# A change to a kernel

A Trainium2 kernel in raw Bass. Each change is traced through the code before it is run; then its result is given, and at the end why.

## The inputs

From the reference program:

~~~python
D_MODEL = 1024
BATCH = 1
SEQ = 512
DEPTH = 2
PLE_DIM = 256
A_HEADS = 8
A_HEAD_DIM = 64
IDX_HEADS = 4
IDX_DIM = 64
TOPK_MAX = 256
B_HEADS = 8
B_NOPE = 64
B_ROPE = 32
B_V = 64
Q_LORA = 384
KV_LORA = 256
C_CH = 512
CONV_W = 31
N_BRANCH = 3
BRANCH_W = 512
FF = (8 * D_MODEL + 3 * 256 - 1) // (3 * 256) * 256
ROPE_THETA = 10000.0
Q_BLOCK = 128
LN_EPS = 1e-5
RMS_EPS = 1e-6
ALPHA = (2 * DEPTH) ** 0.25
OUT_SCALE = (8 * DEPTH) ** -0.25
IN_SIZES = (A_HEADS * A_HEAD_DIM, A_HEAD_DIM, A_HEAD_DIM,
            IDX_HEADS * IDX_DIM, IDX_DIM, IDX_HEADS,
            Q_LORA, KV_LORA, B_ROPE,
            2 * C_CH,
            N_BRANCH * D_MODEL)
IN_SPLITS = tuple(int(v) for v in np.cumsum(IN_SIZES)[:-1])
N_IN = int(sum(IN_SIZES))
kernel_name = "hybrid_dsa_mla_conformer_deepnorm"
_drawn_inputs = setup_inputs
def setup_inputs(seed: int = 0) -> dict:
    key = jax.random.key(seed)
    ks = jax.random.split(key, 24)
    f32 = jnp.float32
    nrm = lambda k, shp, sc: jax.random.normal(k, shp, f32) * sc
    L, D = DEPTH, D_MODEL
    offset = jax.random.randint(ks[2], (BATCH, 1), 0, SEQ, dtype=jnp.int32)
    return {
        "x": nrm(ks[0], (BATCH, SEQ, D), 1.0),
        "p": nrm(ks[1], (DEPTH, BATCH, SEQ, PLE_DIM), 1.0),
        "positions": offset + jnp.arange(SEQ, dtype=jnp.int32)[None, :],
        "w_in": nrm(ks[3], (L, D, N_IN), D ** -0.5),
        "b_gate": nrm(ks[4], (L, N_BRANCH, D), 0.02),
        "q_norm_g": 1.0 + nrm(ks[5], (L, Q_LORA), 0.02),
        "w_uq": nrm(ks[6], (L, Q_LORA, B_HEADS * (B_NOPE + B_ROPE)), Q_LORA ** -0.5),
        "kv_norm_g": 1.0 + nrm(ks[7], (L, KV_LORA), 0.02),
        "w_ukv": nrm(ks[8], (L, KV_LORA, B_HEADS * (B_NOPE + B_V)), KV_LORA ** -0.5),
        "conv_w": nrm(ks[9], (L, CONV_W, C_CH), CONV_W ** -0.5),
        "conv_b": nrm(ks[10], (L, C_CH), 0.02),
        "conv_ln_g": 1.0 + nrm(ks[11], (L, C_CH), 0.02),
        "conv_ln_b": nrm(ks[12], (L, C_CH), 0.02),
        "w_branch": nrm(ks[13], (L, N_BRANCH, BRANCH_W, D), BRANCH_W ** -0.5 * OUT_SCALE),
        "w_out": nrm(ks[14], (L, D, D), D ** -0.5 * OUT_SCALE),
        "ln1_g": 1.0 + nrm(ks[15], (L, D), 0.02),
        "ln1_b": nrm(ks[16], (L, D), 0.02),
        "w_ffn_in": nrm(ks[17], (L, D, 2 * FF), D ** -0.5),
        "w_ffn_out": nrm(ks[18], (L, FF, D), FF ** -0.5 * OUT_SCALE),
        "w_ple_gate": nrm(ks[19], (L, D, D), D ** -0.5),
        "w_ple_proj": nrm(ks[20], (L, PLE_DIM, D), PLE_DIM ** -0.5 * OUT_SCALE),
        "ln2_g": 1.0 + nrm(ks[21], (L, D), 0.02),
        "ln2_b": nrm(ks[22], (L, D), 0.02),
    }
def setup_inputs(seed=0):
    import zlib
    import numpy as np
    out = dict(_drawn_inputs(seed))
    spreads = {}
    factors = {'b_gate': 8.0,
     'q_norm_g': 8.0,
     'w_uq': 3.286,
     'kv_norm_g': 8.0,
     'conv_b': 8.0,
     'conv_ln_g': 8.0,
     'conv_ln_b': 8.0}
    for name, (base, spread) in spreads.items():
        noise = np.random.default_rng([zlib.crc32(name.encode()), seed]).standard_normal(out[name].shape)
        drawn = base * np.exp(spread * noise) if base else spread * noise
        out[name] = __import__('jax').numpy.asarray(drawn.astype(out[name].dtype))
    for name, factor in factors.items():
        out[name] = (out[name] * factor).astype(out[name].dtype)
    return out
~~~

## The kernel

This version passes the check below. Parts that the changes do not touch are left out, as marked.

~~~python
from contextlib import ExitStack
import numpy as np
import concourse.bass as bass
from concourse import mybir
ALU = mybir.AluOpType
ACT = mybir.ActivationFunctionType
F32 = mybir.dt.float32
F32R = mybir.dt.float32r
I32 = mybir.dt.int32
P = 128
D = 1024
S = 512
L = 2
NT = S // P
DK = D // P
# ... lines 16 to 25 left out
FK = FF // P
# ... lines 27 to 37 left out
C_CKV = C_CQ + QL
C_KR = C_CKV + KVL
# ... lines 40 to 45 left out
TOKEN_GROUPS = [("idx", 452, 2, 4), ("cq", 416, 2, 4), ("ckv", 256, 4, 2), ("qa", 512, 2, 4)]
# ... lines 47 to 54 left out
T_BR = T_GATE + GATES
T_OUT = T_BR + 12
T_PP = T_OUT + DK
T_R = T_PP + 4
NR, NG = 2, DK // 2
NS = NG + FK - NR
T_S = T_R + 2 * NR
# ... lines 62 to 65 left out
TILE = 1024
LEAD = 3
WS = 4
# ... lines 69 to 98 left out
SELECT_LATE = SELECT[6 * SELECT_FRONT:]
# ... lines 100 to 169 left out
RING = 2 * WS
KH = DK // 2
FFN_UNITS = []
for _j in range(NS):
    FFN_UNITS += [("a11", _j), ("s3", _j)] + ([("s4", _j - 1)] if _j else [])
    FFN_UNITS += [("s2", _j), ("a12", _j), ("a22", _j), ("s1", _j)]
FFN_UNITS.append(("s4", NS - 1))
UNIT_AT = {u: i for i, u in enumerate(FFN_UNITS)}
NU = len(FFN_UNITS)
LOW_UNITS = [u for u in FFN_UNITS if u[0] not in ("a11", "a12", "a22")]
LOW_UNIT_AT = {u: i for i, u in enumerate(LOW_UNITS)}
NLOW = len(LOW_UNITS)
PRODUCT = {"a11": ("x", 0, 0), "a12": ("x", KH, 0), "s4": ("x", KH, HALF), "s1": ("t", 0, 0), "s3": ("t", 1, 0),
           "s2": ("t", 2, 0), "a22": ("t", 3, 0)}
A_BANK, E_BANK, B_BANK, G_BANK, S1_BANK, S2_BANK, S4_BANK = (0, 1), 2, 3, 4, 5, 6, 7
R_BANKS = ((2, 3), (1, 4))
T3, T2, T4, T1 = 1, 2, 3, 0
# ... lines 187 to 198 stand in the diff
        if kind not in ("a11", "a12", "a22"):
            dve.append((i - 4 + 0.5, ("low", i)))
    for j in range(NS):
        at = {kind: UNIT_AT[(kind, j)] for kind in PRODUCT}
        late = 1 if j < NG else 0
        act += [(at["a11"] + 1, ("m1", j)), (at["s3"] + 1, ("m7", j)), (at["s2"] + 1, ("u2", j)),
                (at["a12"] + 2 + late, ("th first", j)), (at["s4"] + 1, ("th second", j))]
        if j >= NG:
# ... lines 207 to 218 stand in the diff
def raw_count(t):
    if t < T_S + 4:
        return t // 2 + 1
    if t < T_FO:
        return T_S // 2 + (t - T_S) // 4 + 1
    return T_S // 2 + NS // 2 + (t - T_FO) // 2 + 1
# ... lines 225 to 246 left out
        self.engine, self.semaphore, self.base, self.n = engine, semaphore, 0, 0
# ... lines 248 to 252 left out
    def wait(self, back=0):
# ... lines 254 to 256 left out
def build(nc, x_t, ple_t, pos, freq, weights, params, out):
    with ExitStack() as ctx:
# ... lines 259 to 261 left out
        def sem(name):
            return ctx.enter_context(nc.semaphore(name))
        xh = sb("xh", 0, [P, DK, S], F32R)
        xl = sb("xl", 16384, [P, DK, S], F32R)
        wraw = sb("wraw", 32768, [P, 2, TILE])
        wh = sb("wh", 40960, [P, WS, TILE], F32R)
        wl = sb("wl", 57344, [P, WS, TILE], F32R)
# ... lines 269 to 354 left out
        psum = ctx.enter_context(nc.psum_tensor("banks", [P, 8, 512], F32))
        raw_loaded = [sem("raw_loaded0"), sem("raw_loaded1")]
        hi_ready, lo_ready, tile_used = sem("hi_ready"), sem("lo_ready"), sem("tile_used")
# ... lines 358 to 393 left out
            sem("z_ready"), sem("x_high"), sem("x_ready"), sem("z_full"))
        mean_copied, scale_copied, centered_out, scaled_out = (
            sem("mean_copied"), sem("scale_copied"), sem("centered_out"), sem("scaled_out"))
        p_high, p_low, pp_out, gated, h_done, ffn_th, ffn_s, ffn_high = (
            sem("p_high"), sem("p_low"), sem("pp_out"), sem("gated"), sem("h_done"), sem("ffn_th"), sem("ffn_s"),
# ... lines 399 to 404 stand in the diff
        sum1, sum3, sum2, sum4 = sem("sum1"), sem("sum3"), sem("sum2"), sem("sum4")
        m1_copied, m7_copied, u2_copied = sem("m1_copied"), sem("m7_copied"), sem("u2_copied")
        c11_ready, c21_ready, c22_ready = sem("c11_ready"), sem("c21_ready"), sem("c22_ready")
        th_first, th_second, product_first, product_second, high_first, high_second = (
            sem("th_first"), sem("th_second"), sem("product_first"), sem("product_second"), sem("high_first"),
# ... lines 410 to 422 left out
        def raw_tile(j, c):
            return wraw2[c][:] if j % 2 else wraw[:, c, :]
        def raw_unit(kind, j):
# ... lines 426 to 428 left out
                return raw_tile(j, 1)[:, 0:HT] if kind == "a11" else raw_tile(j, 1)[:, HT:TILE]
            if kind == "s3":
                return ring(wl_raw, UNIT_AT[("s3", j)])
            return psum[:, {"s1": S1_BANK, "s2": S2_BANK, "s4": S4_BANK}[kind], :]
# ... lines 433 to 439 left out
        def _(sp):
            for t in range(2):
                sp.dma_start(wraw[:, t, :], weights[t]).then_inc(raw_loaded[t], 16)
                for j in range(2 * t, DK if t else 2):
                    sp.dma_start(u[:, j], x_t[:, j]).then_inc(x_loaded[j], 16)
            sp.wait_ge(first_low, 1)
            def load(t, tile):
                sp.wait_ge(lo_ready, tile - 1)
                sp.dma_start(wraw[:, t, :], weights[bass.ds(tile, 1)].rearrange("a p n -> (a p) n")).then_inc(
# ... lines 449 to 454 stand in the diff
                first = layer * TILES
                with sp.Fori(first // 2 + (layer == 0), (first + T_S) // 2 + 1) as m:
                    for t in range(2):
                        load(t, m * 2 + t)
                for j in range(1, NS + 1):
                    for c in range(2):
                        load_block(j, c, layer, first + T_S + 2 * j + c)
                with sp.Fori((first + T_S) // 2 + NS + 1, (first + TILES) // 2) as m:
                    for t in range(2):
                        load(t, m * 2 + t)
            for k, j in enumerate(OUT_ORDER):
                sp.wait_ge(z_full, k + 1)
                sp.dma_start(out[:, j], u[:, j]).then_inc(out_stored, 16)
            sp.wait_ge(out_stored, 16 * DK)
        @block.gpsimd
        def _(pool):
# ... lines 471 to 481 left out
            def low(t, first):
                pool.wait_ge(hi_ready, first + (t + 1))
                nc.gpsimd.tensor_tensor(wl[:, t % WS, :], wraw[:, t % 2, :], wh[:, t % WS, :].bitcast(F32),
                                        ALU.subtract).then_inc(lo_ready, 1)
            pool.wait_ge(hi_ready, 1)
            nc.gpsimd.tensor_tensor(wl[:, 0, FIRST:TILE], wraw[:, 0, FIRST:TILE], wh[:, 0, FIRST:TILE].bitcast(F32),
                                    ALU.subtract).then_inc(lo_ready, 1)
            for k in range(1, WS):
                low(k, 0)
            def tiles(layer, a, b):
                with pool.Fori(layer * TILES // WS + a // WS, layer * TILES // WS + b // WS) as i:
                    for k in range(WS):
                        low(k, i * WS)
            def tap(layer, k):
                product, acc, h, w = yb[:, 2], yb[:, 3], hconv[:, 0, k:k + S], column("cw", k)
# ... lines 497 to 502 left out
                nc.gpsimd.tensor_scalar(product, h, w, None, ALU.mult).then_inc(product_ready, 1)
                pool.wait_ge(product_ready, at)
                nc.gpsimd.tensor_tensor(acc, acc, product, ALU.add).then_inc(tapped, 1)
            def add_blocks(total, block, layer, j, ready, base, done):
                pool.wait_ge(ready, base + (j + 1))
# ... lines 508 to 510 left out
            for layer in range(L):
                first = layer * TILES
                pool.sem_inc(passed, 1)
                tiles(layer, WS if layer == 0 else 0, T_GATE)
                for t in range(T_GATE, T_OUT):
# ... lines 516 to 518 left out
                    if t in V_LOW_AT:
                        n = V_LOW_AT[t]
                        pool.wait_ge(v_high, layer * BH + (n + 1))
                        nc.gpsimd.tensor_tensor(ukv_r[:, :, n * P + BN:n * P + P], ukv[:, :, n * P + BN:n * P + P],
                                                ukv_r[:, :, n * P:n * P + BN].bitcast(F32),
                                                ALU.subtract).then_inc(v_low, 1)
# ... lines 525 to 530 left out
                    if t == KA_LOW_AT:
                        pool.wait_ge(ka_high, layer + 1)
                        nc.gpsimd.tensor_tensor(ka_l[:], ka_t[:], ka_h[:].bitcast(F32),
                                                ALU.subtract).then_inc(ka_ready, 1)
                        pool.wait_ge(va_high, layer + 1)
                        nc.gpsimd.tensor_tensor(idx_r[:, :, G_VA:G_VA + AD], h_idx[:, :, G_VA:G_VA + AD],
                                                idx_r[:, :, G_VA - AD:G_VA].bitcast(F32),
                                                ALU.subtract).then_inc(va_low, 1)
# ... lines 539 to 541 left out
                    if t == T_BR + 1:
                        for c in range(4):
                            pool.wait_ge(y_high, layer * 12 + (c + 1))
                            nc.gpsimd.tensor_tensor(yl[1][:, c], yb[:, c], yh[1][:, c].bitcast(F32),
                                                    ALU.subtract).then_inc(yb_low, 1)
                    if t == T_BR + 3:
# ... lines 548 to 559 stand in the diff
            pool.wait_ge(u_ready, L * 16 + 2)
            pool.wait_ge(mean_copied, 1)
            for j in POOL_OUT:
                nc.gpsimd.tensor_tensor(u[:, j], u[:, j], sq[1][:, 0], ALU.subtract).then_inc(centered_out, 1)
            pool.wait_ge(scale_copied, 1)
# ... lines 565 to 571 left out
        for g, (name, ncol, nk, tiles) in enumerate(TOKEN_GROUPS):
            col[g] = sum(n for gg, (nm, n, _, _) in enumerate(TOKEN_GROUPS) if gg < g and nm == name)
            for k in range(tiles):
# ... lines 575 to 580 left out
        def _(act):
            act.dma_start(posi, pos).then_inc(tables_in, 16)
            act.dma_start(rope_tmp[:, 0, 0:48], freq).then_inc(tables_in, 16)
            for s in (ssq_ready, warmed):
                act.sem_inc(s, START)
# ... lines 586 to 588 left out
            def high(t, first):
                act.wait_ge(tile_used, first + (max(t - WS + 1, 0) + START))
                act.wait_ge(raw_loaded[t % 2], 16 * (first // TILES * RAWS + raw_count(t)))
                nc.scalar.activation(wh[:, t % WS, :], wraw[:, t % 2, :], ACT.Copy).then_inc(hi_ready, 1)
            def gate(t, first, bank, dst, bias, done):
                act.wait_ge(tile_used, first + (t + 1 + START))
                nc.scalar.activation(dst, psum[:, bank, :], ACT.Tanh, scale=0.5, bias=bias).then_inc(done, 1)
            def attention(layer, first):
                units, turns = layer * UNITS, layer * TURNS
                def arrived(kind, n, part=""):
                    act.wait_ge(turned, turns + (TURN_AT[(kind, n, part)] + 1))
# ... lines 600 to 699 left out
            def input_high(j):
                act.wait_ge(x_loaded[j], 16)
                nc.scalar.activation(xh[:, j], u[:, j], ACT.Copy).then_inc(x_high, 1)
            act.wait_ge(raw_loaded[0], 16)
            nc.scalar.activation(wh[:, 0, 0:FIRST], wraw[:, 0, 0:FIRST], ACT.Copy).then_inc(first_high, 1)
            input_high(0)
            nc.scalar.activation(wh[:, 0, FIRST:TILE], wraw[:, 0, FIRST:TILE], ACT.Copy).then_inc(hi_ready, 1)
# ... lines 707 to 714 left out
            for layer in range(L):
                first = layer * TILES
                for kind, n in FRONT:
                    if kind == "first half":
                        continue
                    if kind == "tile":
# ... lines 721 to 732 left out
                        if n in tile_group:
                            g, k = tile_group[n]
                            name, ncol, _, tiles = TOKEN_GROUPS[g]
# ... lines 736 to 810 left out
                act.wait_ge(tile_used, first + (T_OUT + START))
# ... lines 812 to 834 left out
                for j in range(DK):
                    norm_high(layer, 0, j)
                    if j % 2 == 0:
                        embedding_out(j // 2)
                        if j < 6:
                            high(T_PP + j // 2 + 1 + LEAD, first)
                def ffn(what, n):
                    at = layer * NS
                    used = layer * NU + 1
                    if what == "high":
                        kind, j = FFN_UNITS[n]
                        if n < RING:
                            act.wait_ge(tile_used, first + (T_R + n // 2 + 1 + START))
                        else:
                            act.wait_ge(unit_used, used + (n - RING))
                        if kind in ("a11", "a12", "a22"):
                            c = 0 if kind == "a12" else 1
                            if j % 2:
                                act.wait_ge(raw2_loaded[c], 16 * (layer * NS // 2 + (j + 1) // 2))
                            else:
# ... lines 855 to 860 stand in the diff
                        if n == 0:
                            act.sem_inc(hi_ready, 2 * NS)
                        high_tile(T_FO + n)
                    elif what == "t high":
                        act.wait_ge(t_made, layer * T_MADE[T1] + T_MADE[n])
                        nc.scalar.activation(t_hi[:, n], t_raw[:, n], ACT.Copy,
                                             scale=-1.0 if n in (T2, T4) else 1.0).then_inc(t_high, 1)
                    elif what == "bias":
                        act.wait_ge(x_ready, layer * 16 + (DK + n + 1))
                        act.wait_ge(t_made, layer * T_MADE[T1] + T_MADE[T1])
                        nc.scalar.activation(u[:, n], u[:, n], ACT.Identity, bias=column("l1b", n)).then_inc(x_raw, 1)
                    elif what == "gate":
                        gate(T_R + 2 * n, first, R_BANKS[n][0], th[:, n, :], 0.0, ffn_th)
                    elif what == "hidden high":
                        act.wait_ge(ffn_s, layer * NR + (n + 1))
                        nc.scalar.activation(hh[:, n, :], th[:, n, :], ACT.Copy, scale=0.5).then_inc(ffn_high, 1)
                    elif what == "m1":
                        act.wait_ge(unit_used, used + UNIT_AT[("a11", n)])
# ... lines 879 to 886 left out
                    elif what == "u2":
                        act.wait_ge(unit_used, used + UNIT_AT[("s2", n)])
# ... lines 889 to 896 left out
                    elif what == "th second" and n < NG:
                        act.wait_ge(c22_ready, at + (n + 1))
                        act.wait_ge(unit_used, used + UNIT_AT[("s4", n)])
# ... lines 900 to 903 left out
                        if n == NG:
                            act.wait_ge(h_done, layer * FK + NR)
                        nc.scalar.activation(th_half[0], psum[:, G_BANK, 0:HALF], ACT.Tanh,
                                             scale=0.5).then_inc(th_first, 1)
                    elif what == "high first":
# ... lines 909 to 914 stand in the diff
                        act.wait_ge(unit_used, used + UNIT_AT[("s4", n)])
                        nc.scalar.activation(th_half[1], psum[:, A_BANK[n % 2], 0:HALF], ACT.Tanh,
                                             scale=0.5).then_inc(th_second, 1)
                    elif what == "high second":
                        act.wait_ge(product_second, at + (n + 1))
                        nc.scalar.activation(hh[:, n - NG + NR, HALF:S], psum[:, A_BANK[n % 2], 0:HALF], ACT.Copy,
                                             scale=-0.5).then_inc(high_second, 1)
                def high_tile(t):
                    act.wait_ge(raw_loaded[t % 2], 16 * (layer * RAWS + raw_count(t)))
                    nc.scalar.activation(wh[:, t % WS, :], wraw[:, t % 2, :], ACT.Copy).then_inc(hi_ready, 1)
                high(T_R + LEAD, first)
                for _, (what, n) in FFN_ACT:
                    ffn(what, n)
                for k in range(PARTS * DK):
                    if k == 0:
                        ffn("tile", LEAD)
                    elif T_FO + k + LEAD < TILES or layer < L - 1:
                        high(T_FO + k + LEAD, first)
# ... lines 933 to 955 left out
        def _(pe):
            def three(out, wh_, wl_, xh_, xl_, start, stop, onto=False):
                nc.tensor.matmul(out, wh_, xh_, start=start, stop=False, skip_group_check=onto)
                nc.tensor.matmul(out, wh_, xl_, start=False, stop=False, skip_group_check=onto)
# ... lines 960 to 968 stand in the diff
                for c, bank in enumerate(outs):
                    for k in ks:
                        if ready is not None and c == 0:
                            ready(k)
                        last = three(psum[:, bank, :], h[:, k, c * P:c * P + P], lw[:, k, c * P:c * P + P],
                                     src_h[:, k], src_l[:, k], k == 0, k == nk - 1)
                if ks[-1] == nk - 1:
                    last.then_inc(tile_used, 1)
            def group(t, layer, first):
                g, part = tile_group[t]
                name, ncol, nk, tiles = TOKEN_GROUPS[g]
# ... lines 980 to 991 left out
                src_h, src_l, k0 = (xh, xl, 0) if g < 4 else (ch, cl, 0 if name == "uq" else 3)
# ... lines 993 to 1036 left out
            def attention(layer, first):
# ... lines 1038 to 1082 left out
                def value(hd):
# ... lines 1084 to 1092 left out
                    high, low = pt_h[hd % 2], pt_l
# ... lines 1094 to 1179 left out
            pe.sem_inc(tile_used, START)
# ... lines 1181 to 1183 left out
            pe.sem_inc(passed, 1)
            for layer in range(L):
# ... lines 1186 to 1202 left out
                pe.sem_inc(passed, 1)
# ... lines 1204 to 1226 left out
                def side_by_side(t, bank, src_h, src_l, ready):
                    for c in range(2):
                        arrived(t + c, first)
                    for kk in range(DK):
                        ready(kk)
                        cols = slice(kk * P, kk * P + P)
                        for c in range(2):
                            last = three(psum[:, bank + c, :], wh[:, (t + c) % WS, cols], wl[:, (t + c) % WS, cols],
                                         src_h[:, kk], src_l[:, kk], kk == 0, kk == DK - 1)
                            if kk == DK - 1:
                                last.then_inc(tile_used, 1)
                for k in range(DK):
                    if k < 2:
                        if k == 0:
                            pe.wait_ge(u_ready, layer * 16 + 2)
                            side_by_side(T_OUT, 2, mh, ml, merged_block)
                        continue
                    pe.wait_ge(u_ready, layer * 16 + (k + 1))
                    project(T_OUT + k, first, mh, ml, DK, [2 + k % 2])
# ... lines 1246 to 1249 left out
                    for c in range(2):
                        embedding(q, c, layer, first)
                def x_block(kk):
                    pe.wait_ge(x_ready, layer * 16 + (DK + kk + 1))
# ... lines 1254 to 1260 stand in the diff
                    source, k0, token = PRODUCT[kind]
                    if kind in ("a12", "a22"):
                        arrived(T_S + 2 * j + (kind == "a22"), first)
                    elif kind == "a11":
# ... lines 1265 to 1269 left out
                    if kind == "a11" and j == 1:
                        pe.wait_ge(ffn_s, layer * NR + NR)
                    elif kind == "a11" and j >= NG + 2:
                        pe.wait_ge(h_done, layer * FK + (NR + j - 2 - NG + 1))
                    elif kind == "a11" and j >= 2:
# ... lines 1275 to 1306 left out
                pe.sem_inc(tile_used, 2 * NS)
                for j in range(DK):
                    pe.wait_ge(u_ready, layer * 16 + (DK + j + 1))
                    if j < 2:
                        pe.wait_ge((c21_ready, c11_ready)[j], layer * NS + NS)
# ... lines 1312 to 1320 left out
        def _(dve):
# ... lines 1322 to 1338 left out
            dve.sem_inc(u_ready, 2)
            dve.wait_ge(first_high, 1)
            v.tensor_tensor(wl[:, 0, 0:FIRST], wraw[:, 0, 0:FIRST], wh[:, 0, 0:FIRST].bitcast(F32),
                            ALU.subtract).then_inc(first_low, 1)
            for j in range(DK):
                dve.wait_ge(x_high, j + 1)
                v.tensor_tensor(xl[:, j], u[:, j], xh[:, j].bitcast(F32), ALU.subtract).then_inc(x_ready, 1)
# ... lines 1346 to 1380 left out
            def select(step, back):
# ... lines 1382 to 1386 left out
                dve.sem_inc(passed, 1)
# ... lines 1388 to 1395 left out
            def attention(layer, last_conv_input):
                units, turns = layer * UNITS, layer * TURNS
                acc = psum[:, 5, :]
                def mask(n):
# ... lines 1400 to 1408 left out
                    dve.sem_inc(passed, 1)
# ... lines 1410 to 1416 left out
                def turned_lows(n):
# ... lines 1418 to 1422 left out
                    v.tensor_tensor(turned_blocks(pt_l, n), src, turned_blocks(pt_h[n // NT % 2], n).bitcast(F32),
                                    ALU.subtract).then_inc(prob_low, 1)
# ... lines 1425 to 1448 left out
                def lows(kind, which):
# ... lines 1450 to 1461 left out
                    if mixer == "A":
                        v.tensor_tensor(q_h[AD:P, n % 2, :], psum[0:AD, bank, :], q_h[0:AD, n % 2, :].bitcast(F32),
                                        ALU.subtract)
                        v.tensor_tensor(q_l[0:AD, n % 2, :], psum[AD:P, bank, :], q_l[AD:P, n % 2, :].bitcast(F32),
                                        ALU.subtract).then_inc(qk_low, 1)
                        return
                    rows, hi, lo = (BQ, q_h, q_l) if part == "q" else (BN, k_h, k_l)
                    v.tensor_tensor(lo[0:rows, n % 2, :], psum[0:rows, bank, :], hi[0:rows, n % 2, :].bitcast(F32),
                                    ALU.subtract).then_inc(qk_low, 1)
                    if part == "k" and n == 0:
                        dve.wait_ge(v_high, layer * BH + 1)
                        v.tensor_tensor(ukv_r[:, :, BN:P], ukv[:, :, BN:P], ukv_r[:, :, 0:BN].bitcast(F32),
                                        ALU.subtract).then_inc(v_first, 1)
# ... lines 1475 to 1481 left out
                for slot in range(UNITS + NORM_LAG):
# ... lines 1483 to 1488 left out
                    late = SELECT_LATE[k:k + 2] if k >= 0 else []
# ... lines 1490 to 1506 left out
            def norm(layer, n, start, tile):
# ... lines 1508 to 1568 left out
                v.tensor_tensor(var4, by_square[:, 0:NT], scale4, ALU.subtract).then_inc(var_ready, 1)
# ... lines 1570 to 1584 left out
                for j in range(DK + 1):
# ... lines 1586 to 1595 left out
                    if 0 <= i < DK and not last:
                        dve.wait_ge(x_high, x0 + (DK + i + 1))
                        v.scalar_tensor_tensor(xl[:, i], u[:, i], column(b, i), xh[:, i].bitcast(F32), ALU.add,
                                               ALU.subtract).then_inc(x_ready, 1)
            dve.sem_inc(passed, 1)
            for layer in range(L):
# ... lines 1602 to 1634 left out
                def c_lows(n):
                    dve.wait_ge(scratch_act, layer * SCRATCH + (n + 1))
                    v.scalar_tensor_tensor(cl[:, n - 4], psum[:, n % 4, :], column("gq", n - 4),
                                           ch[:, n - 4].bitcast(F32), ALU.mult, ALU.subtract).then_inc(c_low, 1)
# ... lines 1639 to 1680 left out
                dve.sem_inc(passed, 1)
# ... lines 1682 to 1688 left out
                for c in range(4):
                    dve.wait_ge(y_high, layer * 12 + (5 + c))
                    v.tensor_tensor(yl[0][:, c], ya[:, c], yh[0][:, c].bitcast(F32), ALU.subtract).then_inc(y_low, 1)
                def branch(q):
# ... lines 1693 to 1709 left out
                    if br == 2:
                        for c in range(2):
                            n = 2 * pair + c
                            dve.wait_ge(merged_high, layer * DK + (n + 1))
                            v.scalar_tensor_tensor(ml[:, n], gb[:, n], 0.5, mh[:, n].bitcast(F32), ALU.mult,
                                                   ALU.subtract).then_inc(merged_low, 1)
# ... lines 1716 to 1720 left out
                def swish(j):
# ... lines 1722 to 1725 left out
                    if j >= 1:
                        dve.wait_ge(y_high, layer * 12 + (8 + j))
                        v.scalar_tensor_tensor(yl[2][:, j - 1], conv(j - 1), 0.5,
                                               yh[2][:, j - 1].bitcast(F32), ALU.mult, ALU.subtract).then_inc(y_low, 1)
# ... lines 1730 to 1743 left out
                v.tensor_tensor(pl[:], praw[:], ph[:].bitcast(F32), ALU.subtract).then_inc(p_low, 1)
                steps.stage(layer * V_LAYER + VS_LN1)
                def residual(j):
                    if j < DK:
                        dve.wait_ge(scaled, layer * DK + (j + 1))
                        v.scalar_tensor_tensor(u[:, j], xl[:, j].bitcast(F32), ALPHA, psum[:, 4 + j % 4, :], ALU.mult,
                                               ALU.add).then_inc(residual_ready, 1)
                norm(layer, 0, residual, lambda j: T_OUT + j)
# ... lines 1752 to 1754 left out
                made = layer * T_MADE[T1]
                dve.wait_ge(z_ready, layer * 16 + DK)
                dve.wait_ge(pp_out, layer * DK + DK)
                def ffn(what, n):
                    at = layer * NS
                    used = layer * NU + 1
                    if what == "low":
                        kind, j = FFN_UNITS[n]
# ... lines 1763 to 1768 stand in the diff
                                                   u[:, k, last_half], ALU.add, ALU.subtract).then_inc(t_made, 1)
                    elif what == "t" and n == T2:
                        dve.wait_ge(t_made, made + T_MADE[T3])
                        for k in range(KH):
                            v.scalar_tensor_tensor(t_raw[:, T2, k], u[:, k, first_half], column("l1b", k),
                                                   t_raw[:, T3, k], ALU.add, ALU.add).then_inc(t_made, 1)
                    elif what == "t" and n == T4:
                        dve.wait_ge(t_made, made + T_MADE[T2])
                        for k in range(KH):
                            v.scalar_tensor_tensor(t_raw[:, T4, k], u[:, KH + k, first_half], column("l1b", KH + k),
                                                   t_raw[:, T2, k], ALU.add, ALU.subtract).then_inc(t_made, 1)
                    elif what == "t" and n == T1:
                        v.tensor_tensor(t_raw[:, T1], u[:, 0:KH, first_half], u[:, 0:KH, last_half],
                                        ALU.subtract).then_inc(t_made, 1)
                    elif what == "t low":
                        dve.wait_ge(t_high, layer * 4 + (T_ORDER.index(n) + 1))
                        if n in (T1, T3):
                            ins = v.tensor_tensor(t_lo[:, n], t_raw[:, n], t_hi[:, n].bitcast(F32), ALU.subtract)
# ... lines 1787 to 1790 left out
                    elif what == "hidden":
# ... lines 1792 to 1795 left out
                        dve.wait_ge(tile_used, first + (T_R + 2 * n + 2 + START))
                        v.tensor_tensor(tc, tc, psum[:, R_BANKS[n][1], :], ALU.mult).then_inc(ffn_s, 1)
                    elif what == "hidden low":
                        dve.wait_ge(ffn_high, layer * NR + (n + 1))
                        v.scalar_tensor_tensor(hl[:, n, :], th[:, n, :], 0.5, hh[:, n, :].bitcast(F32), ALU.mult,
                                               ALU.subtract).then_inc(h_done, 1)
                    elif what == "sum3":
                        i, j = UNIT_AT[("s3", n)], n
                        for c in range(2):
                            if j % 2:
                                dve.wait_ge(raw2_loaded[c], 16 * (layer * NS // 2 + (j + 1) // 2))
                            else:
                                dve.wait_ge(raw_loaded[c], 16 * (layer * RAWS + raw_count(T_S + 2 * j + c)))
                        if i < RING:
                            dve.wait_ge(tile_used, first + (T_R + i // 2 + 1 + START))
                        else:
                            dve.wait_ge(unit_used, used + (i - RING))
                        v.tensor_tensor(raw_unit("s3", j), raw_unit("a11", j), raw_unit("a21", j),
                                        ALU.add).then_inc(sum3, 1)
                    elif what == "sum1":
                        if n >= 1:
                            dve.wait_ge(unit_low, layer * NLOW + (LOW_UNIT_AT[("s1", n - 1)] + 1))
                        v.tensor_tensor(raw_unit("s1", n), raw_unit("a22", n), raw_unit("a21", n),
                                        ALU.add).then_inc(sum1, 1)
                    elif what == "sum2":
                        dve.wait_ge(sum1, at + (n + 1))
                        if n >= 1:
                            dve.wait_ge(unit_low, layer * NLOW + (LOW_UNIT_AT[("s2", n - 1)] + 1))
                            dve.wait_ge(sum4, at + n)
                        v.tensor_tensor(raw_unit("s2", n), raw_unit("s1", n), raw_unit("a11", n),
                                        ALU.add).then_inc(sum2, 1)
                    elif what == "sum4":
                        dve.wait_ge(sum2, at + (n + 1))
                        if n >= 1:
                            dve.wait_ge(unit_low, layer * NLOW + (LOW_UNIT_AT[("s4", n - 1)] + 1))
                        v.tensor_tensor(raw_unit("s4", n), raw_unit("s2", n), raw_unit("a12", n),
                                        ALU.add).then_inc(sum4, 1)
# ... lines 1833 to 1840 left out
                    elif what == "c21":
                        dve.wait_ge(unit_used, used + UNIT_AT[("a22", n)])
                        dve.wait_ge(u2_copied, at + (n + 1))
                        if n < NG:
                            v.scalar_tensor_tensor(psum[:, G_BANK, HALF:S], psum[:, E_BANK, 0:HALF], -1.0, u2[:],
                                                   ALU.mult, ALU.subtract).then_inc(c21_ready, 1)
# ... lines 1847 to 1851 left out
                    elif what == "c22":
                        dve.wait_ge(unit_used, used + UNIT_AT[("s1", n)])
                        dve.wait_ge(m7_copied, at + (n + 1))
                        if n < NG:
                            v.scalar_tensor_tensor(psum[:, A_BANK[n % 2], HALF:S], psum[:, A_BANK[n % 2], 0:HALF], -1.0,
                                                   m7[:], ALU.mult, ALU.subtract).then_inc(c22_ready, 1)
# ... lines 1858 to 1867 left out
                    elif what in ("low first", "low second") and n < NG:
                        c = int(what == "low second")
# ... lines 1870 to 1878 left out
                    elif what in ("product first", "product second"):
                        c = int(what == "product second")
                        g = psum[:, A_BANK[n % 2] if c else G_BANK, 0:HALF]
                        dve.wait_ge((th_first, th_second)[c], at + (n + 1))
                        steps.done(v.scalar_tensor_tensor(g, th_half[c], 1.0, g, ALU.add, ALU.mult))
                        steps.wait()
                        dve.wait_ge((c21_ready, c22_ready)[c], at + (n + 1))
                        v.tensor_tensor(g, g, up_half[c], ALU.mult).then_inc((product_first, product_second)[c], 1)
                    elif what == "low first":
# ... lines 1888 to 1893 stand in the diff
                    elif what == "low second":
                        dve.wait_ge(high_second, layer * (NS - NG) + (n - NG + 1))
                        k = n - NG + NR
                        v.scalar_tensor_tensor(hl[:, k, HALF:S], psum[:, A_BANK[n % 2], 0:HALF], -0.5,
                                               hh[:, k, HALF:S].bitcast(F32), ALU.mult, ALU.subtract).then_inc(h_done, 1)
                for _, (what, n) in FFN_DVE:
# ... lines 1900 to 1904 left out
def padded(tiles):
    return np.concatenate([tiles, np.zeros(tiles.shape[:2] + (TILE - tiles.shape[2],), tiles.dtype)], axis=2)
def token_tiles(w, ncol, nk):
    k = w.shape[0] // P
    rows = np.zeros((k // nk, P, nk, TILE // nk), w.dtype)
    rows[:, :, :, 0:ncol] = w.reshape(k // nk, nk, P, ncol).transpose(0, 2, 1, 3)
    return rows.reshape(k // nk, P, TILE)
# ... lines 1912 to 1914 left out
def weight_tiles(w_in, w_uq, w_ukv, w_branch, w_out, w_ffn_in, w_ffn_out, w_ple_gate, w_ple_proj):
# ... lines 1916 to 1919 left out
    tiles = [token_tiles(idx, 452, 2), token_tiles(cq, 416, 2), token_tiles(cols(C_CKV, C_KR), 256, 4),
# ... lines 1921 to 1941 left out
        (a11, a12), (a21, a22) = [np.split(block, 2, axis=2) for block in pair]
# ... lines 1943 to 1948 left out
    return np.concatenate(tiles, axis=0)
_OUT = (P, DK, S)
def kernel(x, p, positions, w_in, b_gate, q_norm_g, w_uq, kv_norm_g, w_ukv, conv_w, conv_b, conv_ln_g, conv_ln_b,
# ... lines 1952 to 1960 left out
    tiles = np.concatenate([weight_tiles(*[w[i] for w in ws]) for i in range(L)], axis=0)
# ... lines 1962 to 1979 left out
    args = [nc.dram_tensor(n, a.shape, mybir.dt.from_np(a.dtype), kind="ExternalInput").ap()
            for n, a in arrays.items()]
    args.append(nc.dram_tensor("out", _OUT, F32, kind="ExternalOutput").ap())
# ... lines 1983 to 1986 left out
~~~

## The check

Each version is built for the chip and then run in the instruction-level simulator with its race detector on. The run must end, and the outputs must be finite and agree with the reference within bounds. A version can fail by a data race, a semaphore race, a deadlock, NaN or inf, wrong values, a read of memory that it has not written, or a refusal by the build. The simulator fills memory that was never written with NaN and refuses most reads of bytes that still belong to an earlier tile. The race detector takes semaphore waits and drains, with what follows from them, as order. Queue order serves between TensorE's matmuls and transposes, except in the row-tile case below; on another engine it does not order a compute instruction's write after an earlier compute instruction's read, whatever the distance. It also counts as data races, when nothing orders them, two engines on one PSUM bank and 32-partition quadrant, reads included; two matmuls from different row tiles of one tiling mode into one bank and quadrant; and two Pool instructions in which different Q7 cores both read or both write the same 16 partitions, the cores being counted from each operand's start partition. A wait on an engine's compute instruction covers its earlier compute instructions. Most reads of SBUF or PSUM bytes last written under another tensor's name are refused, padding included.

## Change 1, to the kernel above

~~~diff
--- before.py
+++ after.py
@@ -187,12 +187,13 @@
 T_MADE = {T3: 4, T2: 8, T4: 12, T1: 13}
 T_ORDER = (T3, T2, T4, T1)
 def ffn_steps():
-    act = [(-9, ("t high", T3)), (-8.9, ("gate", 0)), (-8.8, ("t high", T2)), (-4.4, ("gate", 1)), (-1.4, ("t high", T4)),
+    act = [(-9, ("t high", T3)), (-8.9, ("t high", T2)), (-8.8, ("gate", 0)), (-4.4, ("gate", 1)), (-1.4, ("t high", T4)),
            (1.2, ("t high", T1)), (10, ("hidden high", 0)), (17, ("hidden high", 1))]
     act += [(1.6 + 0.6 * j, ("bias", j)) for j in range(DK)]
-    dve = [(-9, ("t", T3)), (-8.9, ("t", T2)), (-8.8, ("t low", T3)), (-8.7, ("t low", T2)), (-8.6, ("hidden", 0)),
-           (-6, ("sum3", 0)), (-4.6, ("sum1", 0)), (-2.4, ("t", T4)), (-0.3, ("t", T1)), (-0.2, ("t low", T4)),
-           (-0.1, ("t low", T1)), (1.55, ("hidden", 1)), (11, ("hidden low", 0)), (18, ("hidden low", 1))]
+    dve = [(-9.1, ("tile low", T_R + 2)), (-9, ("t", T3)), (-8.95, ("t", T2)), (-8.9, ("tile low", T_R + 3)), (-8.8, ("t low", T3)),
+           (-8.7, ("t low", T2)), (-8.6, ("hidden", 0)), (-6, ("sum3", 0)), (-4.6, ("sum1", 0)), (-3.9, ("sum4", 0)),
+           (-1.4, ("t", T4)), (-0.3, ("t", T1)), (-0.2, ("t low", T4)), (-0.1, ("t low", T1)), (1.55, ("hidden", 1)),
+           (11, ("hidden low", 0)), (18, ("hidden low", 1))]
     pool = []
     for i, (kind, j) in enumerate(FFN_UNITS):
         act.append((i - (6 if kind in ("a12", "a22") else 5) + 0.5, ("high", i)))
@@ -207,12 +208,14 @@
             act += [(at["a22"] + 3, ("high first", j)), (at["s4"] + 3, ("high second", j))]
         dve += [(at["a12"] + 1, ("c11", j)), (at["a22"] + 1, ("c21", j)), (at["s1"] + 1, ("c22", j)),
                 (at["a22"] + 2 + late, ("product first", j)), (at["a22"] + 4, ("low first", j)),
-                (at["s4"] + 2, ("product second", j)), (at["s4"] + 4, ("low second", j)),
-                (at["s2"] - 6, ("sum2", j)), (at["a11"] - 1 + 0.6, ("sum4", j))]
+                (at["s4"] + 2, ("product second", j)), (at["s4"] + (3 if late else 4), ("low second", j)),
+                (at["s2"] - 6, ("sum2", j))]
+        if j:
+            dve.append((at["a11"] - 1 + 0.6, ("sum4", j)))
         pool += [(at[kind] - 5, ("low", at[kind])) for kind in ("a11", "a12", "a22")]
         if j < NS - 1:
             at = UNIT_AT[("a11", j + 1)]
-            dve += [(at - 6 if j else 0.2, ("sum3", j + 1)), (at - 4.4, ("sum1", j + 1))]
+            dve += [(at - 6 if j else 1.56, ("sum3", j + 1)), (at - 4.4, ("sum1", j + 1))]
     act += [(NU - 6 + 0.6, ("tile", 0)), (NU - 4 + 0.6, ("tile", 1)), (NU - 2 + 0.6, ("tile", 2))]
     return [sorted(steps, key=lambda step: step[0]) for steps in (act, dve, pool)]
 FFN_ACT, FFN_DVE, FFN_POOL = ffn_steps()
@@ -399,6 +402,7 @@
             sem("ffn_high"))
         raw2_loaded = [sem("raw2_loaded0"), sem("raw2_loaded1")]
         x_raw = sem("x_raw")
+        r_low = sem("r_low")
         t_made, t_high, t_low = sem("t_made"), sem("t_high"), sem("t_low")
         unit_high, unit_low, unit_used = sem("unit_high"), sem("unit_low"), sem("unit_used")
         a11_low = sem("a11_low")
@@ -449,6 +453,8 @@
                     raw_loaded[t], 16)
             def load_block(j, c, layer, tile):
                 sp.wait_ge(lo_ready, tile - 3)
+                if j >= 2:
+                    sp.wait_ge(sum4, layer * NS + (j - 1))
                 loaded = (raw_loaded, raw2_loaded)[j % 2][c]
                 sp.dma_start(raw_tile(j, c), weights[bass.ds(tile, 1)].rearrange("a p n -> (a p) n")).then_inc(loaded, 16)
             for layer in range(L):
@@ -548,12 +554,16 @@
                         for j in range(1, CK):
                             add_blocks(csq_sum, lambda j: csq[:, j], layer, j, squared_c, layer * CK, csq_added)
                 pool.sem_inc(passed, 1)
-                tiles(layer, T_OUT, T_S)
+                tiles(layer, T_OUT, T_R)
+                for t in range(T_R, T_S - 2):
+                    low(t, first)
+                pool.wait_ge(r_low, layer * 2 + 2)
+                pool.wait_ge(lo_ready, first + (T_S - 2))
+                for _ in range(2):
+                    pool.sem_inc(lo_ready, 1)
                 for _, (what, n) in FFN_POOL:
                     kind, j = FFN_UNITS[n]
                     pool.wait_ge(unit_high, layer * NU + (n + 1))
-                    if kind != "a11":
-                        pool.wait_ge(sum4, layer * NS + (j + 1))
                     nc.gpsimd.tensor_tensor(ring(wl, n), raw_unit(kind, j), ring(wh, n).bitcast(F32),
                                             ALU.subtract).then_inc(a11_low if kind == "a11" else lo_ready, 1)
                 tiles(layer, T_FO, TILES)
@@ -855,6 +865,8 @@
                                 act.wait_ge(raw_loaded[c], 16 * (layer * RAWS + raw_count(T_S + 2 * j + c)))
                         else:
                             act.wait_ge({"s1": sum1, "s2": sum2, "s3": sum3, "s4": sum4}[kind], at + (j + 1))
+                            if kind == "s2" and j == 0:
+                                act.wait_ge(sum4, at + 1)
                         nc.scalar.activation(ring(wh, n), raw_unit(kind, j), ACT.Copy).then_inc(unit_high, 1)
                     elif what == "tile":
                         act.wait_ge(unit_used, used + (NU - RING + 2 * n + 1))
@@ -909,6 +921,7 @@
                         act.wait_ge(product_first, at + (n + 1))
                         if n == NS - 2:
                             act.wait_ge(lo_ready, first + (T_S + 2 * NS - 1))
+                            act.wait_ge(sum4, layer * NS + NS)
                         nc.scalar.activation(hh[:, n - NG + NR, 0:HALF], psum[:, G_BANK, 0:HALF], ACT.Copy,
                                              scale=-0.5).then_inc(high_first, 1)
                     elif what == "th second":
@@ -960,9 +973,10 @@
                 return nc.tensor.matmul(out, wl_, xh_, start=False, stop=stop, skip_group_check=onto)
             def arrived(t, first):
                 pe.wait_ge(lo_ready, first + (t + 1))
-            def project(t, first, src_h, src_l, nk, outs, ready=None, ks=None):
+            def project(t, first, src_h, src_l, nk, outs, ready=None, ks=None, waits=True):
                 ks = range(nk) if ks is None else ks
-                arrived(t, first)
+                if waits:
+                    arrived(t, first)
                 n = len(outs) * P
                 h = wh[:, t % WS, 0:nk * n].rearrange("p (k n) -> p k n", k=nk)
                 lw = wl[:, t % WS, 0:nk * n].rearrange("p (k n) -> p k n", k=nk)
@@ -1254,7 +1268,8 @@
                 side_by_side(T_R, R_BANKS[0][0], xh, xl, x_block)
                 pe.wait_ge(pp_out, layer * DK + DK)
                 for c in range(2):
-                    project(T_R + 2 + c, first, xh, xl, DK, [R_BANKS[1][c]])
+                    pe.wait_ge(r_low, layer * 2 + (c + 1))
+                    project(T_R + 2 + c, first, xh, xl, DK, [R_BANKS[1][c]], waits=False)
                 def unit(i):
                     kind, j = FFN_UNITS[i]
                     at = layer * NS + j
@@ -1763,6 +1778,10 @@
                         dve.wait_ge(unit_high, layer * NU + (n + 1))
                         v.tensor_tensor(ring(wl, n), raw_unit(kind, j), ring(wh, n).bitcast(F32),
                                         ALU.subtract).then_inc(unit_low, 1)
+                    elif what == "tile low":
+                        dve.wait_ge(hi_ready, first + (n + 1))
+                        v.tensor_tensor(wl[:, n % WS, :], wraw[:, n % 2, :], wh[:, n % WS, :].bitcast(F32),
+                                        ALU.subtract).then_inc(r_low, 1)
                     elif what == "t" and n == T3:
                         for k in range(KH):
                             v.scalar_tensor_tensor(t_raw[:, T3, k], u[:, KH + k, last_half], bias_step[:, k:k + 1],
@@ -1888,6 +1907,7 @@
                         dve.wait_ge(high_first, layer * (NS - NG) + (n - NG + 1))
                         if n == NS - 2:
                             dve.wait_ge(lo_ready, first + (T_S + 2 * NS))
+                            dve.wait_ge(sum4, layer * NS + NS)
                         k = n - NG + NR
                         steps.done(v.scalar_tensor_tensor(hl[:, k, 0:HALF], psum[:, G_BANK, 0:HALF], -0.5,
                                                           hh[:, k, 0:HALF].bitcast(F32), ALU.mult, ALU.subtract))
~~~

### Trace

1. The diff in order:
   - `ffn_steps` act: `t high T2` goes before `gate 0`.
   - dve: adds `tile low` for T_R+2 and T_R+3. T4 moves to -1.4, `sum4 0` to -3.9, `sum3 1` to 1.56. For j<NG, `low second` moves one place earlier.
   - New semaphore `r_low`.
   - SP: `load_block` waits `sum4` for j>=2.
   - Pool: lows only up to T_R+1, then waits `r_low` and `lo_ready` and adds 2 to `lo_ready`. The `sum4` wait before a12/a22 lows goes.
   - ACT: `sum4` waits at high of s2(0) and at `high first` n=NS-2.
   - PE: T_R+2 and T_R+3 wait `r_low`, not `lo_ready`.
   - DVE: the `tile low` body, and a `sum4` wait in `low first`.

2. Constants. FF=2816, so FK=22, NG=4, NR=2, NS=24, T_S=T_R+4. For j>=1, a11=7j-1, s3=7j, s4(j-1)=7j+1, s2=7j+2, a12=7j+3, a22=7j+4, s1=7j+5. Block 0 is a11 0, s3 1, s2 2, a12 3, a22 4, s1 5. The old Pool loop ran T_OUT to T_S=T_OUT+16; the new one ends at T_OUT+12, still in whole fours. Tiles T_R..T_R+3 take wl slots 0..3.

3. Is wl slot 2 free when DVE writes it? `tile low` waits `hi_ready >= first + (n + 1)`. ACT's `high(T_R+2)` waited tile_used for T_R-1 tiles, so PE has finished T_R-2, the previous user of slot 2. Slot 3 follows likewise from `high(T_R+3)`. The bytes of wraw and wh arrive through ACT. The operand form (F32, bitcast F32, out F32R on Vector) is that of the `first_low` instruction. Name `wl` is the one PE reads.

4. Can SP overwrite wraw too soon? `load` of T_S waits `lo_ready >= first+T_S-1`. Pool passes T_S-2 only by its two `sem_inc`, after `r_low >= layer*2+2`. Both DVE reads are finished. T_S+1 waits T_S, also behind them.

5. Can `sem_inc` overtake Pool's last low? A sequencer increment does not wait for engine work, as the Trainium skill's PSUM page warns. Here Pool first waits `lo_ready >= first+(T_S-2)`, which needs low(T_R+1) complete. The total is then first+T_S, and 2*NS FFN increments bring it to T_FO, the same count as before. No different increments can meet one wait.

6. PE: `r_low >= layer*2+1`, then +2, from one in-order producer; layer 1 uses 3 and 4. wh slot 2 is covered because DVE waited `hi_ready`. ACT reuses slot 2 for unit 4 after tile_used T_R+3, which follows PE and so follows DVE's read of wh.

7. Is there a cycle at the FFN start? DVE's first step needs `high(T_R+2)`, issued by ACT in the norm loop at j=4; its load needs Pool's low(T_R). `high(T_R+3)` precedes ACT's FFN list and its load needs low(T_R+1). Neither asks anything of DVE's FFN list. ACT `t high T3`, `t high T2` need DVE steps -9 and -8.95, which need nothing later of ACT. DVE -8.9 needs only `high(T_R+3)`. DVE `hidden 0` needs gate 0, now after `t high T2`. No cycle. `t high T2` no longer follows the tile_used wait in gate 0; T3 was already written before that wait. The layout of `t_hi` is left out.

8. The removed Pool wait guarded reloads. Block j overwrites block j-2. For j=2: SP waits lo_ready T_S+1 (c=0) or T_S+2 (c=1), so a12 or a22 lows of block 0 are done, and sum4 >= layer*24+1, so DVE has finished sums 3, 1, 2, 4 of block 0. A middle trip, j=12, asks sum4 11, block 10. The last, j=24, asks 23, block 22. a11's low is earlier on Pool than a22's, and its own count is not needed. j=1 writes wraw2 with lo_ready T_S-1, and block 23 of the previous layer finished its sum4 before `high first` 22 passed.

9. Does the SP wait starve anything? sum4(j-2) stands at 7j-15.4 in DVE's list, sum3(j) needing the load at 7j-7. For j=2, sum4(0) is at -3.9. It closes with room.

10. sum4(0) now comes before `low` of s2(0) (-1.5). It reads bank 6 (`S2_BANK`) on DVE, and ACT's high of s2(0) reads bank 6 too. Could they collide? The new line `act.wait_ge(sum4, at + 1)` orders them. For j=1, DVE's low of unit 9 at 5.5 waits unit_high, and sum4(1) is at 5.6; ACT's read is over. This holds for all later j. Bank 7 is written earlier, but DVE has already waited `z_ready` and all `pp_out`, and R_BANKS use 1 to 4. Its inputs: sum3(0) waited both raw tiles, and sum2(0) at -4 is waited for.

11. Cycle through that wait: ACT high(2) at -2.5 needs DVE up to -3.9, whose needs on ACT are `high(T_R+2)`, `high(T_R+3)`, gate 0 and the t highs, all earlier, plus tile_used T_R and T_R+1 and loads. Closed. T4 at -1.4 follows low of unit 2, needing ACT high(2); ACT `t high T4` at -1.4 is later than that. sum3(1) at 1.56 precedes ACT high(7) at 2.5; `hidden 1` before it needs gate 1 (-4.4) and PE tiles. sum1(1) at 1.6 needs the low of s1(0) at 1.5, which needs high(5) at 0.5. All forward.

12. End of the blocks: `high first` 22 is at ACT position 161. It waits sum4 24, DVE 159.6. That needs sum2(23) at 157 and low of s4(22), unit 162, at 158.5, whose high is at 157.5 on ACT. The former Pool wait implied the same condition. DVE's own wait at 162 is after 159.6. The hh/hl slices written there are thereby behind the final a12 read by sum4(23).

13. `low second` for j<NG moves to s4+3=7j+11, tied with c11(j+1) at 7j+11; the sort is stable and block j is appended first, so it runs before c11(j+1). Does it lose a wait it leaned on? product second at s4+2 still precedes it, and ACT has no step for it. Its body is partly left out, so this cannot be closed from the printed lines; nothing printed contradicts it.

14. No fault was found. The riskiest new access is DVE's read of wraw for T_R+2 and T_R+3 against SP's reload, closed by `pool.wait_ge(r_low, layer * 2 + 2)` before the `lo_ready` increments; next is sum4(0) on bank 6, closed by the ACT wait. Residual doubt lies in the left-out body of `low second` and the layout of `t_hi`. The forecast is a pass.

Verdict before the run: it passes the check (chance of passing: 86 in 100).

### Result

The version passed the check. It also gave the right result on a Trainium2 chip.

## Why change 1 passed

A near version failed with a data race:

~~~text
PsumBankConflict: PSUM bank conflict (core 0): Activation READ(banks) and the earlier DVE READ(banks) both use PSUM bank 6, partitions 0-31, and nothing orders them: the earlier instruction is DVE instruction #764 and engine Activation is only synchronized with DVE instructions through #763.
Prior Instruction I-19373 : DVE TensorTensor wait:S[sum2]>=1 out=[dt.float32@banks_set+3584:[[4096, 128], [1, 512]]] in=[dt.float32@banks_set+3072:[[4096, 128], [1, 512]], dt.float32@sb_wraw_51_set+512:[[2048, 128], [1, 512]]] op=AluOpType.add  update:S[sum4]++1
[cut]
~~~

From that version to this one:

~~~diff
--- before.py
+++ after.py
@@ -559,5 +559,7 @@
                     low(t, first)
                 pool.wait_ge(r_low, layer * 2 + 2)
-                pool.sem_inc(lo_ready, 2)
+                pool.wait_ge(lo_ready, first + (T_S - 2))
+                for _ in range(2):
+                    pool.sem_inc(lo_ready, 1)
                 for _, (what, n) in FFN_POOL:
                     kind, j = FFN_UNITS[n]
@@ -864,4 +866,6 @@
                         else:
                             act.wait_ge({"s1": sum1, "s2": sum2, "s3": sum3, "s4": sum4}[kind], at + (j + 1))
+                            if kind == "s2" and j == 0:
+                                act.wait_ge(sum4, at + 1)
                         nc.scalar.activation(ring(wh, n), raw_unit(kind, j), ACT.Copy).then_inc(unit_high, 1)
                     elif what == "tile":
~~~

The place most easily broken is bank 6 around unit s2(0). The change moves `("sum4", 0)` to -3.9, directly after `sum2` at -4, where it reads bank 6 (`S2_BANK`) on DVE. ACT's high of s2(0), at -2.5, reads the same bank. Its `sum2` wait covers DVE only through `sum2`, not the later `sum4`.

The near version showed this: ACT was "only synchronized with DVE instructions through #763", while #764, waiting `S[sum2]>=1` and updating `sum4`, read bank 6 (offset 3072) and wrote bank 7 (3584). The deciding rule is in the stated check and the message: two engines on one bank and quadrant need an order, reads included. The Trainium skill's PSUM page gives it for the chip too.

`act.wait_ge(sum4, at + 1)` supplies the order. It closes no cycle, since `sum4` 0 needs nothing later from ACT. For j>=1, `sum4` stands at 7j-1.4, behind DVE's low of s2 at 7j-1.5, which waits for ACT's high.

The other differing lines are Pool's `lo_ready` wait before its two `sem_inc`. They ensure that low(T_R+1) has completed before the count is raised. The message does not name that pair; what the old `sem_inc(lo_ready, 2)` alone would do is not run.

The trace in hindsight. The forecast was right. Step 10 decided it: `sum4` 0 and ACT's high of s2(0) both read bank 6, and the new ACT wait orders them; step 11 showed that wait makes no cycle. Step 5 covered the other line the near version lacked.



Step 13 rested on the left-out part of `low second`, step 7 left the layout of `t_hi` open, and step 12's link from `hh`/`hl` to the a12 bytes rests on unprinted addresses. The pass shows no fault from any of them in the simulator, and the chip gave the right result.

To carry over. When a step that only reads a PSUM bank is moved ahead of another engine's read of that bank, check that this engine's wait covers the moved reader itself, not just the instruction that produced the data.
